# A change to a kernel

A Trainium2 kernel in Tile. Each change is traced through the code before it is run; then its result is given, and at the end why.

## The inputs

From the reference program:

~~~python
D_MODEL = 1024
BATCH = 1
SEQ = 1024
DEPTH = 1
N_META = 16
HGRN_HEAD_V = 128
HGRN_WIDTH = D_MODEL // 2
HGRN_HEADS = HGRN_WIDTH // HGRN_HEAD_V
HGRN_EXPAND = 128
HGRN_KDIM = HGRN_HEADS * HGRN_EXPAND
CHUNK = 64
POOL_WINDOWS = (2, 4, 8, 16)
POOL_GROUPS = len(POOL_WINDOWS)
POOL_WIDTH = D_MODEL // 2
POOL_GROUP_DIM = POOL_WIDTH // POOL_GROUPS
D_FF = 2816
CONV_WIDTH = 3
EPS = 1e-6
LOG_FLOOR = 1e-30
SPLITS = (HGRN_KDIM, HGRN_KDIM, HGRN_WIDTH, HGRN_WIDTH, POOL_WIDTH, D_MODEL, D_MODEL)
IN_COLS = sum(SPLITS)
kernel_name = "hybrid_hgrn2_pool_convffn_trunk"
_drawn_inputs = setup_inputs
def setup_inputs(seed: int = 0) -> dict:
    key = jax.random.key(seed)
    ks = jax.random.split(key, 24)
    nrm = lambda k, shape, s: jax.random.normal(k, shape, jnp.float32) * s
    gain = lambda k, shape: 1.0 + nrm(k, shape, 0.05)
    return {
        "x": nrm(ks[0], (BATCH, SEQ, D_MODEL), 1.0),
        "meta_tokens": nrm(ks[1], (N_META, D_MODEL), 1.0),
        "mix_norm_pre": gain(ks[2], (DEPTH, D_MODEL)),
        "mix_norm_post": gain(ks[3], (DEPTH, D_MODEL)),
        "w_in": nrm(ks[4], (DEPTH, D_MODEL, IN_COLS), D_MODEL ** -0.5),
        "hgrn_lower_bounds": nrm(ks[5], (DEPTH, HGRN_KDIM), 0.5),
        "hgrn_out_norm": gain(ks[6], (DEPTH, HGRN_WIDTH)),
        "w_branch_hgrn": nrm(ks[7], (DEPTH, HGRN_WIDTH, D_MODEL), HGRN_WIDTH ** -0.5),
        "pool_proj": nrm(ks[8], (DEPTH, POOL_GROUPS, POOL_GROUP_DIM, POOL_GROUP_DIM), POOL_GROUP_DIM ** -0.5),
        "pool_scale": gain(ks[9], (DEPTH, POOL_WIDTH)),
        "w_branch_pool": nrm(ks[10], (DEPTH, POOL_WIDTH, D_MODEL), POOL_WIDTH ** -0.5),
        "w_out": nrm(ks[11], (DEPTH, D_MODEL, D_MODEL), D_MODEL ** -0.5),
        "ffn_norm_pre": gain(ks[12], (DEPTH, D_MODEL)),
        "ffn_norm_post": gain(ks[13], (DEPTH, D_MODEL)),
        "ffn_w_gate": nrm(ks[14], (DEPTH, D_MODEL, D_FF), D_MODEL ** -0.5),
        "ffn_w_up": nrm(ks[15], (DEPTH, D_MODEL, D_FF), D_MODEL ** -0.5),
        "ffn_conv_w": nrm(ks[16], (DEPTH, CONV_WIDTH, D_FF), CONV_WIDTH ** -0.5),
        "ffn_conv_b": nrm(ks[17], (DEPTH, D_FF), 0.02),
        "ffn_w_down": nrm(ks[18], (DEPTH, D_FF, D_MODEL), D_FF ** -0.5),
    }
def setup_inputs(seed=0):
    import zlib
    import numpy as np
    out = dict(_drawn_inputs(seed))
    spreads = {}
    factors = {'ffn_conv_b': 4.908}
    for name, (base, spread) in spreads.items():
        noise = np.random.default_rng([zlib.crc32(name.encode()), seed]).standard_normal(out[name].shape)
        drawn = base * np.exp(spread * noise) if base else spread * noise
        out[name] = __import__('jax').numpy.asarray(drawn.astype(out[name].dtype))
    for name, factor in factors.items():
        out[name] = (out[name] * factor).astype(out[name].dtype)
    return out
~~~

## The kernel

This version passes the check below. Parts that the changes do not touch are left out, as marked.

~~~python
from contextlib import ExitStack
import concourse.bass as bass
import concourse.tile as tile
from concourse import mybir
from concourse.masks import make_identity
from concourse._compat import with_exitstack
F32 = mybir.dt.float32
F32R = mybir.dt.float32r
U8 = mybir.dt.uint8
AF = mybir.ActivationFunctionType
ALU = mybir.AluOpType
P = 128
D = 1024
SEQ = 1024
NM = 16
L = SEQ + NM
KD = D // P
HALO = 2
T0 = NM - HALO
TQ = L - T0
CW = TQ // 3
HEADS = 4
B = 32
NCH = 8
FF = 2816
KF = FF // P
POOL_WINDOWS = (2, 4, 8, 16)
EPS = 1e-6
LOG_FLOOR = 1e-30
LSPLIT = 2.0 ** -60
LUP = 2.0 ** 60
KT = 6
HT = 514
EARLY = 4
EARLY_F = 6
EARLY_G = 2
SUMS_AT = {5: (2,), 6: (2, 1), 8: (3,), 9: (1, 3), 10: (1, 4), 11: (4, 0), 12: (0, 0)}
FM_SLOTS = 24
NRAW = 3
ZA = 4
AHEAD = 3
ORDER = ("F0 c0 Q0 h0 F1 h0 c1 Q1 h0 h1 F2 h1 c2 h0 Q2 h1 h2 G2 h0 h1 h2 h0 F3 h0 h2 c3 PV0 h1 h2 h1 Q3 h3 h1 "
         "h3 h1 PV1 h3 sp0 PV2 h2 h3 sa1 sp1 sp2 PP0 h2 PV3 h2 h3 sp3 PP1 h0 G3 h3 PP2 h3 PP3 BB0 h2 BB1 BB2 "
         "sa2 BB3 h3 BB4 BB5 sa0 sa3 BA0 BA1 BB6 BA2 BB7 BA3 BA4 BA5 BA6 BA7")
TRUNC = False
CH_ALL = [(0, 348), (348, 346), (694, 346)]
CH_Q = [(0, CW), (CW, CW), (2 * CW, CW)]
@with_exitstack
def trunk_kernel(ctx: ExitStack, tc: tile.TileContext, x, meta_tokens, mix_norm_pre,
# ... lines 50 to 55 left out
    const = ctx.enter_context(tc.tile_pool(name="const", bufs=1))
    upool = ctx.enter_context(tc.tile_pool(name="upool", bufs=2))
    wst = ctx.enter_context(tc.tile_pool(name="wst", bufs=3))
    sm = ctx.enter_context(tc.tile_pool(name="sm", bufs=4))
    PSUM = bass.MemoryType.PSUM
    stage = {}
    def open_pool(key, bufs, space=bass.MemoryType.SB):
        stage[key] = ExitStack()
        cnt[0] += 1
        stage[key, "p"] = stage[key].enter_context(
            tc.tile_pool(name=f"{key}{cnt[0]}", bufs=bufs, space=space, reuse_waits="tile"))
    def close_pool(*keys):
        for key in keys:
            stage[key].close()
    dram = ctx.enter_context(tc.tile_pool(name="dram", bufs=1, space=bass.MemoryType.DRAM))
    def nm(s):
        cnt[0] += 1
        return f"{s}_{cnt[0]}"
    def slot(n, dtype=F32, name="s"):
        return stage["fm", "p"].tile([P, n], dtype, tag="fm", name=nm(name), padded_shape=[P, L])
    def ubig(dtype, name, n=KD * L):
        return upool.tile([P, n], dtype, tag="u", name=nm(name), padded_shape=[P, KD * L])
    def bank(name="ps"):
        return stage["ps", "p"].tile([P, 512], F32, tag="ps", name=nm(name))
    def pair(name):
        return stage["pf", "p"].tile([P, 1024], F32, tag="pf", name=nm(name))
    def pair_banks(name="pt"):
        t = pair(name)
        return t[:, :512], t[:, 512:]
    def wraw_tile():
        return wst.tile([P, 1024], F32, tag="wraw", name=nm("wraw"), bufs=NRAW)
    def small(shape, name, tag, bufs=4):
        return sm.tile(shape, F32, tag=tag, name=nm(name), bufs=bufs)
    def rr(a):
        return a.bitcast(F32)
    open_pool("fm", FM_SLOTS)
    open_pool("ps", 8, PSUM)
    eps_t = const.tile([P, 1], F32, name="eps_t")
    dve.memset(eps_t, EPS)
    act.activation(small([P, 1], "std", "ns"), eps_t, AF.Sqrt)
    ident = const.tile([P, P], F32, name="ident")
    make_identity(nc, ident)
    onesm = const.tile([P, P], F32, name="onesm")
    pool_e.memset(onesm, 1.0 / P)
    def gain_bc(src, name):
        t = slot(D, name=name)
        nc.sync.dma_start(t, src[0].partition_broadcast(P))
        return t
    def wsplit(src, n_k, n_c, eng=dve):
        raw = wst.tile([P, n_k * n_c], F32, tag="wraw", name=nm("wraw"), bufs=NRAW, padded_shape=[P, 1024])
        nc.sync.dma_start(raw.rearrange("p (k c) -> p k c", k=n_k), src)
        hi = wst.tile([P, n_k * n_c], F32R, tag="whi", name=nm("whi"), padded_shape=[P, 1024])
        lo = wst.tile([P, n_k * n_c], F32R, tag="wlo", name=nm("wlo"), padded_shape=[P, 1024])
        act.copy(hi, raw)
        eng.tensor_tensor(lo, raw, rr(hi), ALU.subtract)
        return (hi.rearrange("p (k c) -> p k c", k=n_k), lo.rearrange("p (k c) -> p k c", k=n_k))
    class Loader:
        def __init__(self, srcs, get=wsplit):
            self.srcs, self.get, self.got, self.at = srcs, get, [], 0
            self.ahead()
        def ahead(self):
            while len(self.got) < min(len(self.srcs), self.at + AHEAD):
                self.got.append(self.get(*self.srcs[len(self.got)]))
        def next(self):
            self.at += 1
            return self.got[self.at - 1]
    def wblock(w, k0, n_k, c0, n_c):
        return w[k0 * P : (k0 + n_k) * P, c0 : c0 + n_c].rearrange("(k p) c -> p k c", p=P)
    def mm3(ps, a, b, first, last):
        (ahi, alo), (bhi, blo) = a, b
        pe.matmul(ps, ahi, bhi, start=first, stop=False)
        pe.matmul(ps, ahi, blo, start=False, stop=False)
        pe.matmul(ps, alo, bhi, start=False, stop=last)
# ... lines 129 to 142 left out
    class Strassen:
        ORDER = ("P1", "P2", "P6", "P5", "P3", "P7", "P4")
        MOVING = dict(P1="b11", P2="b21", P3="b22", P4="t4", P5="t1", P6="t2", P7="t3")
        def __init__(self, units, run, early, quarters, span, put, whole, keep=None):
            self.units, self.run, self.early, self.bq = units, run, early, quarters
            self.span, self.put, self.whole, self.keep = span, put, whole, keep
            self.raws, self.sums, self.p1s, self.halves = {}, {}, {}, {}
            self.seq = []
            for e in range(0, early, 2):
                self.seq += [(e, "P1"), (e + 1, "P1"), (e, "P2"), (e + 1, "P2")]
            for u in run:
                self.seq += [(u, p) for p in self.ORDER if u >= early or p not in ("P1", "P2")]
            self.got, self.at, self.hand = [], 0, False
        def upto(self, n):
            self.ahead(n - self.at)
        def ahead(self, n):
            while len(self.got) < min(len(self.seq), self.at + n):
                i = len(self.got)
                if i % 2 == 0:
                    self.hi = wst.tile([P, 1024], F32R, tag="whi", name=nm("whi"))
                    self.lo = wst.tile([P, 1024], F32R, tag="wlo", name=nm("wlo"))
                hi, lo = (t[:, (i % 2) * 512 : (i % 2) * 512 + 512].rearrange("p (k c) -> p k c", k=4)
                          for t in (self.hi, self.lo))
                src = self.operand(*self.seq[i])
                act.copy(hi, src)
                dve.tensor_tensor(lo, src, rr(hi), ALU.subtract)
                self.got.append((hi, lo))
        def load_first(self, u, tile_=None):
            w, c = self.units[u]
            t = tile_ or wraw_tile()
            nc.sync.dma_start(t.rearrange("p (k c) -> p k c", k=KD), wblock(w, 0, KD, c, P))
            v = t.rearrange("p (k c) -> p k c", k=KD)
            self.raws[u, "first"] = (v[:, :4], v[:, 4:])
        def load_unit(self, u):
            if (u, "raw") in self.raws:
                return
            w, c = self.units[u]
            ab = []
            for h in range(2):
                t = wraw_tile()
                v = t.rearrange("p (k c) -> p k c", k=4)
                self.loaded = nc.sync.dma_start(v, wblock(w, 4 * h, 4, c, 2 * P))
                ab.append(v)
            a11, a21, a12, a22 = ab[0][:, :, :P], ab[0][:, :, P:], ab[1][:, :, :P], ab[1][:, :, P:]
            self.raws[u, "raw"] = (a11, a12, a22)
            sa, sb = slot(1024, name="swa"), slot(1024, name="swb")
            s1, s2, s3, s4 = (t[:, i * 512 : (i + 1) * 512].rearrange("p (k c) -> p k c", k=4)
                              for t in (sa, sb) for i in range(2))
            pool_e.tensor_tensor(s1, a21, a22, ALU.add)
            pool_e.tensor_tensor(s2, s1, a11, ALU.subtract)
            pool_e.tensor_tensor(s3, a11, a21, ALU.subtract)
            pool_e.tensor_tensor(s4, a12, s2, ALU.subtract)
            self.sums[u] = (s1, s2, s3, s4)
        def operand(self, u, p):
            if (u, "first") in self.raws and p in ("P1", "P2"):
                return self.raws[u, "first"][p == "P2"]
            if p in ("P1", "P2", "P4"):
                return self.raws[u, "raw"][("P1", "P2", "P4").index(p)]
            return self.sums[u][("P5", "P6", "P7", "P3").index(p)]
        def product(self, u, p, then=None):
            assert self.seq[self.at] == (u, p)
            x = pair(p)
            self.at += 1
            whi, wlo = self.got[self.at - 1]
            q = self.MOVING[p]
            c0, o0, n = self.span(u)
# ... lines 209 to 225 left out
        def half(self, key, i, n, name):
            if key not in self.halves:
                self.halves[key] = slot(2 * HT, name=name)
            return self.halves[key][:, i * HT : i * HT + n]
        def begin(self):
            self.load_first(0)
            self.load_first(1)
            self.ahead(4)
            self.load_first(2)
            self.load_first(3)
        def first(self, u):
            n = self.span(u)[2]
            key = (("e", u // 2), u % 2) if u < self.early else (("u", u), 0)
            self.p1s[u] = self.keep(u) if self.keep and u < self.early else self.half(*key, n, "p1")
            return (lambda: self.product(u, "P1", lambda x: act.copy(self.p1s[u], x)),
                    lambda: self.product(u, "P2", lambda x: self.put(u, 0, 0, self.p1s[u], x)))
        def start_pair(self, e):
            p = [self.first(e + i) for i in range(2)]
            if e + 2 >= self.early:
                self.load_unit(self.run[0])
            return p
        def rest(self, u):
            p1 = u2 = self.p1s[u]
            if self.keep and u < self.early:
                u2 = self.half(("u", u), 0, self.span(u)[2], "p1")
            dve.tensor_tensor(u2, p1, self.product(u, "P6"), ALU.add)
            x5 = self.product(u, "P5")
            self.put(u, 0, 1, u2, x5, self.product(u, "P3"))
            self.whole(u, 0)
            dve.tensor_tensor(u2, u2, self.product(u, "P7"), ALU.add)
            self.put(u, 1, 1, u2, x5)
            self.put(u, 1, 0, u2, self.product(u, "P4"))
            self.whole(u, 1)
        def finish(self):
            for i, u in enumerate(self.run):
                if i + 1 < len(self.run):
                    self.load_unit(self.run[i + 1])
                if u >= self.early:
                    for f in self.first(u):
                        f()
                self.rest(u)
    def halves_tmp(n):
        t = slot(8 * n, name=nm("tt"))
        return [t[:, i * 4 * n : (i + 1) * 4 * n].rearrange("p (k t) -> p k t", k=4) for i in range(2)]
    def parts(q, d, bq):
        n = 4 // len(bq[q])
        return [(slice(i * n, (i + 1) * n), t[:, :, d]) for i, t in enumerate(bq[q])]
    def put(q, src, d, eng, bq=None):
        for (ks, hi), (_, lo) in zip(parts(q + "h", d, bq or fq), parts(q + "l", d, bq or fq)):
            act.copy(hi, src[:, ks])
            eng.tensor_tensor(lo, src[:, ks], rr(hi), ALU.subtract)
    def row_rstd(ssq, rows, tag):
        std = small([P, 1], "std", tag + "s")
        act.activation(std[:rows], ssq[:rows], AF.Sqrt, bias=eps_t[:rows], scale=1.0 / D)
        rstd = small([P, 1], "rstd", tag + "r")
        dve.reciprocal(rstd[:rows], std[:rows])
        return rstd
    def norm_steps(row, rows, gbc):
        ssq = small([P, 1], "ssq", "nq")
        un = slot(D, name="un")
        act.activation(un[:rows], row[:rows], AF.Square, accum_out=ssq[:rows])
        rstd = row_rstd(ssq, rows, "n")
        yield un
        for j in range(2):
            n = slice(j * 512, (j + 1) * 512)
            dve.scalar_tensor_tensor(un[:rows, n], row[:rows, n], rstd[:rows], gbc[:rows, n], ALU.mult, ALU.mult)
            yield un
    def norm_rows(row, rows, gbc):
        return list(norm_steps(row, rows, gbc))[-1]
    def feature_steps(un, rows, uhi, ulo, t_at, more=None):
        for j in range(2):
            pt = bank("pt")
            for i in range(4):
                k = 4 * j + i
                pe.transpose(pt[:, i * rows : (i + 1) * rows], un[:rows, k * P : (k + 1) * P], ident[:rows, :rows])
            src = pt[:, : 4 * rows].rearrange("p (i t) -> p i t", i=4)
            h = uhi[:, 4 * j : 4 * j + 4, t_at : t_at + rows]
            act.copy(h, src)
            yield
            dve.tensor_tensor(ulo[:, 4 * j : 4 * j + 4, t_at : t_at + rows], src, rr(h), ALU.subtract)
            if more:
                more(j, src)
            yield
    def to_features(*args):
        for _ in feature_steps(*args):
            pass
# ... lines 312 to 314 left out
    WIN = w_in[0]
    CQ, CF, CI, CG, CV, CA, CB = 0, 512, 1024, 1536, 2048, 2560, 3584
    row_tiles = [(0, NM)] + [(NM + P * i, P) for i in range(NCH)]
    def load_row(t0, rows):
        row = slot(D, name="row")
        src = meta_tokens[:, :] if t0 == 0 else x[0, t0 - NM : t0 - NM + rows, :]
        nc.sync.dma_start(row[:rows], src)
        return row
    def load_wi(j):
        raw = slot(1024, name="wiraw")
        nc.sync.dma_start(raw.rearrange("p (k c) -> p k c", k=2), wblock(WIN, 2 * j, 2, CI, 512))
        return raw
# ... lines 327 to 333 left out
    NPR = 4 * KF + 3 * HEADS
    for at, n, src in ((0, 3 * KF, ffn_conv_w[0].rearrange("j (f p) -> (j f) p", p=P)),
                       (3 * KF, KF, ffn_conv_b[0].rearrange("(f p) -> f p", p=P)),
                       (4 * KF, HEADS, hgrn_lower_bounds[0].rearrange("(h p) -> h p", p=P)),
                       (4 * KF + HEADS, HEADS, hgrn_out_norm[0].rearrange("(h p) -> h p", p=P)),
                       (4 * KF + 2 * HEADS, HEADS, pool_scale[0].rearrange("(h p) -> h p", p=P))):
        nc.sync.dma_start(prow[at : at + n], src)
    par = const.tile([P, NPR], F32, name="par")
    cvw = par[:, : 3 * KF].rearrange("p (j f) -> p j f", j=3)
    cvb = par[:, 3 * KF : 4 * KF]
    lbt, ong, psc = (par[:, 4 * KF + i * HEADS : 4 * KF + (i + 1) * HEADS] for i in range(3))
    lb = const.tile([P, HEADS], F32, name="lb")
    oml = const.tile([P, HEADS], F32, name="oml")
    def params():
# ... lines 348 to 350 left out
        gam = const.tile([P, HEADS], F32, name="gam")
        gsum = const.tile([P, HEADS], F32, name="gsum")
        dve.tensor_tensor(gam, lbt, lbt, ALU.subtract)
        act.activation(gam, gam, AF.Exp)
        dve.reciprocal(gsum, gam)
        dve.tensor_tensor(gam, gam, gsum, ALU.mult)
        dve.tensor_tensor(lb, gam, gam, ALU.subtract)
        dve.tensor_scalar(lb, lb, 0.0, 1.0, ALU.max, ALU.min)
        dve.tensor_scalar(oml, lb, -1.0, 1.0, ALU.mult, ALU.add)
    ones1 = slot(P, name="ones1")
    dve.memset(ones1[:1], 1.0)
    g1 = slot(D, name="g1")
    junk_bank = bank("pj")
    def warm(n):
        for _ in range(n):
            pe.matmul(junk_bank[:, :P], onesm, ident, start=True, stop=True)
# ... lines 367 to 371 left out
    def split_wi(raw):
        if len(wi) < 3:
            hi, lo = (wst.tile([P, 1024], F32R, tag=t, name=nm(t)) for t in ("whi", "wlo"))
        else:
            hi, lo = slot(1024, F32R, "wihi"), slot(1024, F32R, "wilo")
        act.copy(hi, raw)
        dve.tensor_tensor(lo, raw, rr(hi), ALU.subtract)
        wi.append((hi, lo))
    def v_mm(ps, t0, k):
        hi, lo = wi[k // 2]
        c = slice((k % 2) * 512, (k % 2) * 512 + 512)
        mm3(ps[:, :], (uhi[:, k, t0 : t0 + P], ulo[:, k, t0 : t0 + P]), (hi[:, c], lo[:, c]), k == 0, k == KD - 1)
    def v_out(ps, t0):
        if t0 == 0:
            act.copy(vmeta[:NM], ps[:NM, :])
        else:
            v = slot(512, name="v")
            act.copy(v, ps)
            nc.sync.dma_start(vd[(t0 - NM) // P], v)
    uns = {}
    def v_norm(i):
        if i < len(vtiles):
            uns[i] = norm_rows(rows_in[i], vtiles[i][1], g1)
    t12 = {}
    def sums_of(t0):
        a = slice(t0 - 512, t0 - 512 + P)
        t1, t2 = t12[a.start] = halves_tmp(P)
        def more(j, src):
            if j == 0:
                dve.tensor_tensor(t1, src, rr(uhi[:, :4, a]), ALU.subtract)
                dve.tensor_tensor(t1, t1, rr(ulo[:, :4, a]), ALU.subtract)
            else:
                dve.tensor_tensor(t2, src, t1, ALU.subtract)
        return more
    def v_feat(i):
        if i < len(vtiles):
            t0, rows = vtiles[i]
            to_features(uns[i], rows, uhi, ulo, t0, sums_of(t0) if t0 >= NM + 5 * P else None)
    vd = dram.tile([NCH, P, 512], F32, name="vscr")
    vmeta = const.tile([P, 512], F32, name="vmeta")
    LEVELS = (2, 4, 8, 16)
    masks = {}
    mbase = const.tile([P, B], U8, name="mbase")
    mtmps = slot(P + len(LEVELS) * P // 2, name="mtmps")
    mtmp = mtmps[:, :P]
    def own_blocks(dst, src, n):
        for i in range(P // B):
            r = slice(i * B, (i + 1) * B)
            pool_e.tensor_copy(dst[r], src[r, i * n : (i + 1) * n])
    pool_e.memset(mtmp, 1.0)
    pool_e.affine_select(out=mtmp, in_=mtmp, compare_op=ALU.is_ge, fill=0.0, base=0,
# ... lines 423 to 426 left out
    for i, h in enumerate(LEVELS):
# ... lines 428 to 433 left out
        masks[h] = const.tile([P, B // 2], U8, name=f"mask{h}")
        own_blocks(masks[h], mt, B // 2)
    again = const.tile([P, L], U8, name="again")
# ... lines 437 to 439 left out
    def V(c, h):
        return heads[h]["v"][:, c * P : (c + 1) * P]
    def u_all(k, lo, n):
        return uhi[:, k, lo : lo + n], ulo[:, k, lo : lo + n]
    def u_q(k, lo, n):
        return uhi[:, k, T0 + lo : T0 + lo + n], ulo[:, k, T0 + lo : T0 + lo + n]
    def blocks(t, lo, h):
        return t[:, lo:L].rearrange("p (b two h) -> p b two h", two=2, h=h)
    heads = [dict() for _ in range(HEADS)]
    sgs = {}
    def post_f(h, pf):
        kk, b, f, f2 = slot(L, name="kk"), slot(L, name="b"), slot(L, name="f"), slot(L, name="f2")
        for (lo, n), ps in zip(CH_ALL, pf):
            act.activation(f[:, lo : lo + n], ps[:, :n], AF.Sigmoid)
            act.activation(kk[:, lo : lo + n], ps[:, :n], AF.Sigmoid, scale=-1.0)
        return lambda: chain_f(h, kk, b, f, f2)
    def chain_f(h, kk, b, f, f2):
        dve.tensor_scalar(f, f, oml[:, h : h + 1], lb[:, h : h + 1], ALU.mult, ALU.add)
        dve.tensor_scalar(f2, f, LOG_FLOOR, LSPLIT, ALU.max, ALU.min)
        dve.tensor_scalar(f, f, LSPLIT, None, ALU.max)
        act.activation(f2, f2, AF.Ln, scale=LUP)
        act.activation(f, f, AF.Ln)
        dve.tensor_tensor(f, f, f2, ALU.add)
        dve.tensor_tensor_scan(b, again, f, 0.0, ALU.mult, ALU.add)
        heads[h].update(kk=kk, b=b, f=f)
    def post_q(h, pq):
        q = slot(L, name="q")
        for (lo, n), ps in zip(CH_ALL, pq):
            act.activation(q[:, lo : lo + n], ps[:, :n], AF.Copy, scale=oml[:, h : h + 1])
        heads[h]["q"] = q
    def head_steps(h):
# ... lines 471 to 474 left out
        sc = slot(NCH * P, name="sc")
        scm = small([NM, NM], "scm", "scm", 2)
        pool_e.memset(sc, 0.0)
        near = small([P, NCH * B], "near", "near", 2)
        pool_e.memset(near, 0.0)
        pool_e.memset(scm, 0.0)
        def level_in(lv):
# ... lines 482 to 488 left out
            act.activation(db[:, :, 1, :], db[:, :, 1, :], AF.Exp)
            act.activation(db[:, :, 0, :], db[:, :, 0, :], AF.Exp, scale=-1.0)
            dve.tensor_tensor(db[:, :, 1, :], db[:, :, 1, :], blocks(q, lo, lv)[:, :, 1, :], ALU.mult)
            dve.tensor_tensor(db[:, :, 0, :], db[:, :, 0, :], blocks(kk, lo, lv)[:, :, 0, :], ALU.mult)
            return d
        def level_mm(lv, qk):
            ps = bank("sl")
            half = lv >= B
            for c in range(NCH):
# ... lines 498 to 504 left out
                for i in range(P // B):
                    own = qk[:, t + i * B : t + (i + 1) * B]
                    rhs = own.rearrange("p (b two h) -> p b two h", two=2, h=lv)[:, :, 1, :]
                    pe.matmul(ps[i * B : (i + 1) * B, c * B // 2 : (c + 1) * B // 2], own, rhs, start=True, stop=True)
            pm = None
            if 2 * lv <= NM:
# ... lines 511 to 514 left out
        def level_out(lv, ps, pm):
# ... lines 516 to 523 left out
            dve.copy_predicated(near.rearrange("p (c b two h) -> p c b two h", c=NCH, two=2, h=lv)[:, :, :, 1, :],
                                masks[lv].rearrange("p (o b h) -> p o b h", o=1, h=lv).to_broadcast([P, NCH, n // lv, lv]),
                                ps[:, : NCH * n].rearrange("p (c b h) -> p c b h", c=NCH, h=lv))
            if pm is not None:
                dve.copy_predicated(scm.rearrange("p (b two h) -> p b two h", two=2, h=lv)[:, :, 1, :],
                                    masks[lv][:NM, : NM // 2].rearrange("p (b h) -> p b h", h=lv),
# ... lines 530 to 538 left out
        act.activation(qs, b, AF.Exp)
        for t0, n, w in ((0, 1, NM), (NM, NCH, P)):
            bc = b[:, t0 : t0 + n * w].rearrange("p (c t) -> p c t", t=w)
            kc = kd[:, t0 : t0 + n * w].rearrange("p (c t) -> p c t", t=w)
            dve.tensor_tensor(kc, bc[:, :, w - 1 : w].to_broadcast([P, n, w]), bc, ALU.subtract)
        act.activation(kd, kd, AF.Exp)
        ebl = small([P, NCH], "ebl", "ebl", 2)
        act.activation(ebl.rearrange("p (c t) -> p c t", t=1),
                       b[:, NM:L].rearrange("p (c t) -> p c t", t=P)[:, :, P - 1 : P], AF.Exp)
        dve.tensor_tensor(kd, kd, kk, ALU.mult)
        dve.tensor_tensor(qs, qs, q, ALU.mult)
        e1 = slot(L, name="e1")
        lo2 = lf.rearrange("p (b two) -> p b two", two=2)[:, :, 1]
        act.activation(e1[:, : L // 2], lo2, AF.Exp)
        act.activation(e1[:, L // 2 :], lo2, AF.Exp, scale=-1.0)
        q2 = q.rearrange("p (b two) -> p b two", two=2)[:, :, 1]
        k2 = kk.rearrange("p (b two) -> p b two", two=2)[:, :, 1]
        dve.tensor_tensor(q2, q2, e1[:, : L // 2], ALU.mult)
        dve.tensor_tensor(k2, k2, e1[:, L // 2 :], ALU.mult)
        yield
        kt = slot(NCH * P, name="kt")
# ... lines 560 to 566 left out
        pe.transpose(pm[:NM, :P], kd[:, :NM], ident)
        ktm = small([NM, P], "ktm", "ktm", 2)
        act.copy(ktm, pm[:NM, :P])
        ps = bank("sb")
        for c in range(NCH):
            for i in range(P // B):
                own = slice(NM + c * P + i * B, NM + c * P + (i + 1) * B)
                pe.matmul(ps[i * B : (i + 1) * B, c * B : (c + 1) * B], kk[:, own], q[:, own], start=True, stop=True)
        near3 = near.rearrange("p (c t) -> p c t", c=NCH)
        dve.copy_predicated(near3, mbase.rearrange("p (o t) -> p o t", o=1).to_broadcast([P, NCH, B]),
# ... lines 577 to 588 left out
        for j in range(2):
# ... lines 590 to 594 left out
            for c in cs:
                i = c - 4 * j
                dve.scalar_tensor_tensor(st[:, (c + 1) * P : (c + 2) * P], st[:, c * P : (c + 1) * P],
                                         ebl[:, c : c + 1], ps[:, i * P : (i + 1) * P], ALU.mult, ALU.add)
        yield
        o, rs = slot(TQ, name="o"), slot(TQ, name="rs")
# ... lines 601 to 606 left out
        for j in range(2):
# ... lines 608 to 614 left out
            act.copy(o[:, HALO + j * 512 : HALO + (j + 1) * 512], ps)
        act.activation(rs, o, AF.Square)
        yield
        for lo, n in CH_Q:
            ps = bank("ms")
            pe.matmul(ps[:, :n], onesm, rs[:, lo : lo + n], start=True, stop=True)
            act.activation(rs[:, lo : lo + n], ps[:, :n], AF.Ln, bias=eps_t)
        act.activation(rs, rs, AF.Exp, scale=-0.5)
        dve.scalar_tensor_tensor(o, o, ong[:, h : h + 1], rs, ALU.mult, ALU.mult)
        sg = sgs[h]
        dve.tensor_tensor(o, o, sg, ALU.mult)
        heads[h] = dict(o=o)
    sgd = dram.tile([EARLY_G, P, TQ], F32, name="gscr")
    def post_g(h, pg):
        sg = slot(TQ, name="sg")
        for (lo, n), ps in zip(CH_Q, pg):
            act.activation(sg[:, lo : lo + n], ps[:, :n], AF.Sigmoid)
        if h < EARLY_G:
            nc.sync.dma_start(sgd[h], sg)
        else:
            sgs[h] = sg
    pooled, pin = {}, {}
    phi, plo = [None] * HEADS, [None] * HEADS
    def post_pv(g, pv):
        w = POOL_WINDOWS[g]
        vp, cur = slot(L, name="vp"), slot(L, name="cur")
        for (lo, n), ps in zip(CH_ALL, pv):
            act.copy(vp[:, lo : lo + n], ps[:, :n])
        dve.tensor_tensor_scan(cur[:, :w], vp[:, :w], vp[:, :w], 0.0, ALU.add, ALU.bypass)
        dve.tensor_tensor_scan(cur[:, w:], vp[:, w:], vp[:, : L - w], cur[:, w - 1 : w], ALU.add, ALU.subtract)
        pooled[g] = (cur, vp)
    def pool_split(g):
        w = POOL_WINDOWS[g]
        cur, vp = pooled[g]
        if w > T0 + 1:
            c1 = small([P, 1], "c1", "c1", 2)
            dve.tensor_reduce(c1, vp[:, 0 : T0 + 1], mybir.AxisListType.X, ALU.add)
            dve.tensor_scalar(cur[:, T0 : T0 + 1], c1, float(w) / (T0 + 1), None, ALU.mult)
        dve.scalar_tensor_tensor(cur[:, T0:L], cur[:, T0:L], 1.0 / w, vp[:, T0:L], ALU.mult, ALU.subtract)
        pin[g] = split(cur[:, T0:L], "pl")
    def split(src, name):
        hi, lo_ = slot(TQ, F32R, name + "h"), slot(TQ, F32R, name + "l")
        act.copy(hi, src)
        dve.tensor_tensor(lo_, src, rr(hi), ALU.subtract)
        return hi, lo_
    def post_pp(g, pp):
        a, b_ = slot(TQ, F32R, "phi"), slot(TQ, F32R, "plo")
        for (lo, n), ps in zip(CH_Q, pp):
            act.activation(a[:, lo : lo + n], ps[:, :n], AF.Copy, scale=psc[:, g : g + 1])
            dve.scalar_tensor_tensor(b_[:, lo : lo + n], ps[:, :n], psc[:, g : g + 1], rr(a[:, lo : lo + n]),
                                     ALU.mult, ALU.subtract)
        phi[g], plo[g] = a, b_
    sas, sbs, z = {}, {}, {}
    sd = dram.tile([2 * KD, P, TQ], F32, name="sscr")
    def put_gate(u, i, h, a, b, c=None):
        g = slot(HT, name="sg")
        dve.tensor_tensor(g, a, b, ALU.add)
        if c is not None:
            dve.tensor_tensor(g, g, c, ALU.add)
        act.activation(g, g, AF.Sigmoid)
        if h == 0:
            nc.sync.dma_start(sd[2 * u + i, :, :HT], g)
        else:
            nc.sync.dma_start(sd[2 * u + i, :, HT:], g[:, HALO:])
    def load_gate(d, b, m):
        d[m] = slot(TQ, name="sa")
        nc.sync.dma_start(d[m], sd[b * KD + m])
    def post_branch(d, m, qa):
        for (lo, n), ps in zip(CH_Q, qa):
            dve.tensor_tensor(d[m][:, lo : lo + n], d[m][:, lo : lo + n], ps[:, :n], ALU.mult)
    ahl = {}
    def a_x(k, lo, n):
        return ahl[k][0][:, lo : lo + n], ahl[k][1][:, lo : lo + n]
    def p_x(k, lo, n):
        return phi[k][:, lo : lo + n], plo[k][:, lo : lo + n]
# ... lines 690 to 708 left out
    gq = {}
    for q, i, t0 in (("b11", 0, T0), ("b21", 1, T0), ("b22", 1, T0 + 512)):
        for h, u in (("h", uhi), ("l", ulo)):
            gq[q + h] = [u[:, 4 * i : 4 * i + 4, t0 : t0 + HT]]
    def two_halves(q):
        for h in "hl":
            gq[q + h] = [slot(2 * HT, F32R, q + h).rearrange("p (k t) -> p k t", k=2) for _ in range(2)]
# ... lines 716 to 743 left out
    E = mybir.EngineType
# ... lines 745 to 829 left out
    def split_z(c, k):
        zc = slot(2 * CW, F32R, "zc")
        zh, zl = zc[:, :CW], zc[:, CW:]
        act.copy(zh, z[k][:, c * CW : (c + 1) * CW])
        dve.tensor_tensor(zl, z[k][:, c * CW : (c + 1) * CW], rr(zh), ALU.subtract)
        return zh, zl
    z0 = []
    gens, after = {}, {}
    for kind, i in order:
# ... lines 839 to 847 left out
        if kind == "h":
            if i not in gens:
                gens[i] = head_steps(i)
            next(gens[i], None)
# ... lines 852 to 860 left out
        after[kind, i] = post(banks)
# ... lines 862 to 867 left out
    hs = dram.tile([TQ, D], F32, name="hscr")
    close_pool("ps")
    open_pool("pf", 4, PSUM)
    Q = 4 * HT
# ... lines 872 to 876 left out
    def add_quarters(*names):
        for q in names:
            for h in "hl":
                fq[q + h] = [slot(2 * HT, F32R, q + h).rearrange("p (k t) -> p k t", k=2) for _ in range(2)]
    g2 = gain_bc(mix_norm_post, "g2")
    g3 = gain_bc(ffn_norm_pre, "g3")
    RT = CW // 3
    wlos = [dram.tile([P, D], F32, name=f"wlos{k}") for k in range(KD)]
    def wo_parts(c, k):
        if c == 0:
            hi, lo = wsplit(wblock(w_out[0], k, 1, 0, D), 1, D)
            pool_e.dma_start(wlos[k], rr(lo[:, 0]))
            return hi, lo
        raw = wraw_tile()
        nc.sync.dma_start(raw, w_out[0][k * P : (k + 1) * P])
        hi, lo = (wst.tile([P, D], F32R, tag=t, name=nm(t)) for t in ("whi", "wlo"))
        nc.sync.dma_start(rr(lo), wlos[k])
        act.copy(hi, raw)
        return [t.rearrange("p (k c) -> p k c", k=1) for t in (hi, lo)]
    turns = [list(range(KD)), [5, 6, 7, 4, 3, 2, 1, 0], [2, 1, 0, 3, 4, 5, 6, 7]]
    steps = [(c, k) for c in range(3) for k in turns[c]]
    def wo_step(c, k):
        i = steps.index((c, k))
        if c > 0 and i % KD < 3:
            return wo.got[max(j for j in range(i) if steps[j][1] == k)]
        return wo_parts(c, k)
# ... lines 903 to 905 left out
    def by_rows(move):
        for r in (slice(0, RT - HALO), slice(RT - HALO, RT)):
            move(r)
    def load_res(t0):
        row = slot(D, name="row2")
        if t0 == 0:
            nc.sync.dma_start(row[:HALO], meta_tokens[T0:NM, :])
            nc.sync.dma_start(row[HALO:RT], x[0, 0 : RT - HALO, :])
        else:
            by_rows(lambda r: nc.sync.dma_start(row[r], x[0, t0 - HALO + r.start : t0 - HALO + r.stop, :]))
        return row
    def t_tmp(n, name):
        return slot(n, name=nm(name))
    def to_quarters(un, t_at, banks):
        for j in range(2):
            for i in range(4):
                k = 4 * j + i
                pe.transpose(banks[j][:, i * RT : (i + 1) * RT], un[:RT, k * P : (k + 1) * P], ident[:RT, :RT])
        srcs = [b_[:, : 4 * RT].rearrange("p (k t) -> p k t", k=4) for b_ in banks]
        n1 = max(0, min(RT, HT - t_at))
        f = max(0, HT - HALO - t_at)
        n2 = RT - f
        yield
        if n1:
            for src, q in zip(srcs, ("b11", "b21")):
                put(q, src[:, :, :n1], slice(t_at, t_at + n1), dve)
        if n2 <= 0:
            return
        d = slice(t_at + f - (HT - HALO), t_at + RT - (HT - HALO))
        b12, b22 = (src[:, :, f:] for src in srcs)
        c12, c22 = halves_tmp(n2)
        act.copy(c12, b12)
        act.copy(c22, b22)
        yield
        t1, t2 = halves_tmp(n2)
        combine(dve, t1, c12, ALU.subtract, "b11", d)
        put_hi("t1", t1, d)
        dve.tensor_tensor(t2, c22, t1, ALU.subtract)
        put_hi("t2", t2, d)
        dve.tensor_tensor(c12, c22, c12, ALU.subtract)
        put_lo("t1", t1, d)
        put_lo("t2", t2, d)
        yield
        put_hi("b22", c22, d)
        put_hi("t3", c12, d)
        put_lo("b22", c22, d)
        put_lo("t3", c12, d)
        yield
        combine(dve, t2, t2, ALU.subtract, "b21", d)
        put_hi("t4", t2, d, -1.0)
        put_lo("t4", t2, d, -1.0)
    def put_hi(q, src, d, sign=1.0):
        for ks, hi in parts(q + "h", d, fq):
            act.activation(hi, src[:, ks], AF.Copy, scale=sign) if sign < 0 else act.copy(hi, src[:, ks])
    def put_lo(q, src, d, sign=1.0):
        for (ks, hi), (_, lo) in zip(parts(q + "h", d, fq), parts(q + "l", d, fq)):
            if sign < 0:
                dve.scalar_tensor_tensor(lo, src[:, ks], sign, rr(hi), ALU.mult, ALU.subtract)
            else:
                dve.tensor_tensor(lo, src[:, ks], rr(hi), ALU.subtract)
    def combine(eng, dst, src, op, q, d):
        for h in "hl":
            for ks, t in parts(q + h, d, fq):
                eng.tensor_tensor(dst[:, ks], src[:, ks], rr(t), op)
            src = dst
    rows, z_at = {}, {}
    def next_z(n):
        for i in range(len(z_at), min(len(z_at) + n, 3 * KD)):
            z_at[i] = split_z(*steps[i])
    def mix_tile(s_, w, x_, i):
        (whi, wlo), (zh, zl) = w, z_at[s_]
        k = s_ % KD
        t = slice(i * RT, (i + 1) * RT)
        for j in range(2):
            n = slice(j * 512, (j + 1) * 512)
            mm3(x_[:RT, n], (zh[:, t], zl[:, t]), (whi[:, 0, n], wlo[:, 0, n]), k == 0, k == KD - 1)
    class Rows:
        def __init__(self, c, tiles_):
            self.t0 = [c * CW + i * RT for i in range(3)]
            self.x, self.m, self.un, self.ssq = tiles_, [], [], []
        def take(self, i):
            m1, ssq = slot(D, name="m1"), small([P, 1], "ssq2", "mq", 6)
            junk = t_tmp(D, "junk")
            act.activation(junk[:RT], self.x[i][:RT], AF.Square, accum_out=ssq[:RT])
            dve.tensor_tensor(m1[:RT], self.x[i][:RT], g2[:RT], ALU.mult)
            self.m.append(m1)
            self.ssq.append(ssq)
        def add(self, i):
            m1, t0 = self.m[i], self.t0[i]
            rstd = row_rstd(self.ssq[i], RT, "m")
            dve.scalar_tensor_tensor(m1[:RT], m1[:RT], rstd[:RT], rows.pop(t0)[:RT], ALU.mult, ALU.add)
            by_rows(lambda r: nc.sync.dma_start(hs[t0 + r.start : t0 + r.stop, :], m1[r]))
        def norm(self, i):
            m1, ssq, un = self.m[i], small([P, 1], "ssq", "nq"), slot(D, name="un")
            act.activation(un[:RT], m1[:RT], AF.Square, accum_out=ssq[:RT])
            rstd = row_rstd(ssq, RT, "n")
            dve.scalar_tensor_tensor(un[:RT], m1[:RT], rstd[:RT], g3[:RT], ALU.mult, ALU.mult)
            self.un.append(un)
        def feat(self, i):
            return to_quarters(self.un[i], self.t0[i], pair_banks())
    def load_rows(c):
        rows.update({c * CW + i * RT: load_res(c * CW + i * RT) for i in range(3)})
    WD = ffn_w_down[0]
    KH = KF // 2
    ysum = [dram.tile([P, 7, 512], F32, name=f"ysum{k}") for k in range(KH)]
    wsum = [dram.tile([P, 4, 512], F32, name=f"wsum{k}") for k in range(KH)]
    def store_y(m):
        y, k = ya_[m], m % KH
        s3 = slot(512, name="ys")
        pool_e.tensor_tensor(s3, y[:, 0], y[:, 1], ALU.add)
        if m < KH:
            nc.sync.dma_start(ysum[k][:, 0:2], y)
            nc.sync.dma_start(ysum[k][:, 3:6], s3.rearrange("p (o t) -> p o t", o=1).to_broadcast([P, 3, 512]))
        else:
            nc.sync.dma_start(ysum[k][:, 6], y[:, 0])
            nc.sync.dma_start(ysum[k][:, 2], y[:, 1])
            pool_e.dma_start(ysum[k][:, 1:4:2], y[:, 1:2].to_broadcast([P, 2, 512]), accum_op=ALU.add)
            pool_e.dma_start(ysum[k][:, 5], s3, accum_op=ALU.add)
    def sum_w(k):
        up_, dn = (WD[(KH * j + k) * P : (KH * j + k + 1) * P].rearrange("p (j c) -> p j c", j=2) for j in range(2))
        with tc.issue_after(ffn.loaded.ins):
            nc.sync.dma_start(wsum[k][:, 0:2], up_)
            nc.sync.dma_start(wsum[k][:, 2:4], dn)
        for n, (d, src) in enumerate(((0, up_[:, 1]), (1, dn[:, 1]), (3, wsum[k][:, 0]), (2, wsum[k][:, 3]))):
            later.append((tick[0] + (1, 1, 2, 3)[n], wsum[k][:, d], src))
    later, tick = [], [0]
    def add_later(all_=False):
        tick[0] += 1
        for e in [e for e in later if all_ or e[0] <= tick[0]]:
            later.remove(e)
            pool_e.dma_start(e[1], e[2], accum_op=ALU.add)
    UNITS = ([(j, 0) for j in range(EARLY_F)] + [(j, 1) for j in range(EARLY_F)]
             + [(j, up) for j in range(EARLY_F, KF // 2) for up in range(2)])
    RUN = [u for e in range(EARLY_F) for u in (e, e + EARLY_F)] + list(range(2 * EARLY_F, len(UNITS)))
    def span(up):
        return (2, 0, HT - 2) if up else (0, 254, HT)
    gs, ya_ = {}, {}
    def gate_tile(m):
        if m not in gs:
            gs[m] = slot(2 * HT, name="g").rearrange("p (h t) -> p h t", h=2)
        return gs[m]
    def conv(m):
        if m not in ya_:
            ya_[m] = slot(SEQ, name="y").rearrange("p (h t) -> p h t", h=2)
        g, a = gs[m], ya_[m]
        n = HT - HALO
        dve.tensor_scalar(a, g[:, :, 2 : 2 + n], cvw[:, 2, m : m + 1], cvb[:, m : m + 1], ALU.mult, ALU.add)
        for j in (1, 0):
            dve.scalar_tensor_tensor(a, g[:, :, j : j + n], cvw[:, j, m : m + 1], a, ALU.mult, ALU.add)
        act.activation(a, a, AF.Gelu_apprx_tanh)
    def put_ffn(u, i, h, a, b, c=None):
        j, up = UNITS[u]
        m = 2 * j + i
        d = ffn.half(("u", u), 1, HT - HALO, "w") if up else gate_tile(m)[:, h]
        dve.tensor_tensor(d, a, b, ALU.add)
        if c is not None:
            dve.tensor_tensor(d, d, c, ALU.add)
        if up and m < KH:
            dve.scalar_tensor_tensor(ya_[m][:, h], d, -1.0, ya_[m][:, h], ALU.mult, ALU.mult)
        elif up:
            dve.tensor_tensor(ya_[m][:, h], ya_[m][:, h], d, ALU.mult)
    def whole_ffn(u, i):
        j, up = UNITS[u]
# ... lines 1069 to 1072 left out
        elif i == 0:
            sum_w(j)
        if not up:
            conv(m)
        if u == len(UNITS) - 2 and i == 1:
            for k in range(3):
                load_ops(0, k)
        if u == len(UNITS) - 1 and i == 0:
            preps[0] = prep(0, 0)
    ffn = Strassen([((ffn_w_up if up else ffn_w_gate)[0], 2 * j * P) for j, up in UNITS], RUN, EARLY_F, fq,
                   lambda u: span(UNITS[u][1]), put_ffn, whole_ffn,
                   lambda u: gate_tile(2 * UNITS[u][0])[:, 1])
    big, loads, preps, rot = [], {}, {}, [0]
    def next_rot():
        rot[0] += 1
        return rot[0] % 2
    def load_ops(s_, k):
# ... lines 1090 to 1093 left out
        if s_ == 3:
            t = loads[s_, k] = wst.tile([P, 1024], F32, tag="wlo", name=nm("yw"))
# ... lines 1096 to 1100 left out
        else:
            y, w = wst.tile([P, 1024], F32, tag="whi", name=nm("yt")), wraw_tile()
# ... lines 1103 to 1110 left out
    def cut(hi, lo, src):
        act.copy(hi, src)
        dve.tensor_tensor(lo, src, rr(hi), ALU.subtract)
    def prep(s_, k):
        if not big:
            big.append(ubig(F32, "acc", 8 * SEQ).rearrange("p (k c) -> p k c", k=8))
            big.append(ubig(F32R, "rot", 8 * SEQ).rearrange("p (k c) -> p k c", k=8))
        load_ops(s_, k)
        y, w = loads.pop((s_, k))
        i = next_rot()
        yh, yl, wh, wl = (big[1][:, 2 * j + i, :] for j in range(4))
        cut(wh, wl, w)
        cut(yh, yl, y)
        return [((yh[:, h], yl[:, h]), (wh[:, h], wl[:, h])) for h in (slice(0, 512), slice(512, 1024))]
    z_at.update(enumerate(z0))
    last, fs = None, []
    load_rows(0)
    with tc.manual_schedule(engines={E.PE, E.Activation, E.DVE, E.Pool}):
        for c in range(3):
            tiles_ = [pair("pm") for _ in range(3)]
            own = Rows(c, tiles_)
            for k in range(KD if c < 2 else KD - 3):
                w = wo.next()
                for i in range(3):
                    mix_tile(c * KD + k, w, tiles_[i], i)
                if k == KD - 1:
                    for i in range(3):
                        own.take(i)
                wo.ahead()
                next_z(1)
                if k == 0 and c > 0:
                    load_rows(c)
                if last:
                    if k < 2:
                        last.norm(k + 1)
                    if k in (1, 2, 3):
                        if c == 2 and k == 2:
                            add_quarters("t2", "t3", "t4")
                        fs.append(last.feat(k - 1))
                        for _ in range(4):
                            next(fs[-1], None)
            if c < 2:
                own.add(0)
                own.add(1)
                own.norm(0)
                own.add(2)
                last = own
        def mix_last(i):
            for k in range(KD - 3, KD):
                mix_tile(2 * KD + k, ws[k - KD + 3], tiles_[i], i)
        def first(u):
            act.copy(ffn.p1s[u], ffn.product(u, "P1"))
        def second(u):
            return lambda x=ffn.product(u, "P2"): ffn.put(u, 0, 0, ffn.p1s[u], x)
        ffn.hand = True
        for u in range(EARLY_F):
            ffn.p1s[u] = None
        for u in range(3):
            ffn.load_first(u)
        ws = [wo.next() for _ in range(3)]
        f = []
        mix_last(0)
        own.take(0)
        own.add(0)
        mix_last(1)
        own.take(1)
        own.norm(0)
        ffn.upto(2)
        own.add(1)
        mix_last(2)
        own.take(2)
        own.norm(1)
        for u in range(2):
            ffn.p1s[u] = ffn.keep(u)
        first(0)
        f.append(own.feat(0))
        next(f[0])
        next(f[0])
        own.add(2)
        ffn.upto(4)
        ffn.load_first(3)
        ffn.load_first(4)
        next(f[0])
        first(1)
        f.append(own.feat(1))
        next(f[1])
        own.norm(2)
        next(f[1])
        g = [second(0)]
        f.append(own.feat(2))
        next(f[2])
        ffn.upto(6)
        next(f[1])
        next(f[2])
        g.append(second(1))
        g[0]()
        ffn.upto(8)
        next(f[2])
        next(f[0])
        next(fs[-2], None)
        next(fs[-1], None)
        ffn.load_first(5, slot(1024, name="raw"))
        ffn.load_unit(RUN[0])
        for u in range(2, 4):
            ffn.p1s[u] = ffn.keep(u)
            first(u)
        g[1]()
        g.append(second(2))
        next(f[1])
        ffn.upto(10)
        g.append(second(3))
        g[2]()
        next(f[2])
        for u in range(4, 6):
            ffn.p1s[u] = ffn.keep(u)
        first(4)
        next(f[0], None)
        g[3]()
        ffn.upto(12)
        first(5)
        next(f[1], None)
        g.append(second(4))
        next(f[2], None)
        g[4]()
        g.append(second(5))
        ffn.upto(14)
        g[5]()
        ffn.hand = False
    with tc.manual_schedule(engines={E.Pool}):
        ffn.finish()
        add_later(True)
    close_pool("pf")
    open_pool("ps", 8, PSUM)
    g4 = gain_bc(ffn_norm_post, "g4")
    ssq4 = const.tile([P, 2, NCH], F32, name="ssq4")
    NT = NCH // 2
    def acc(i):
        return [big[0][:, 2 * i + t // 2, (t % 2) * 512 : (t % 2) * 512 + 512] for t in range(NT)]
    u2, c21, c12, c11 = (acc(i) for i in range(4))
    c22 = u2
    def multiply(banks, ops, first, last, tiles=range(NT)):
        (yh, yl), (wh, wl) = ops
        for t in tiles:
            tt = slice(t * P, (t + 1) * P)
            mm3(banks[t], (yh[:, tt], yl[:, tt]), (wh, wl), first, last)
    def prep_last(k, hold):
        load_ops(3, k)
        if hold:
            hi, lo = slot(1024, F32R, "yh"), slot(1024, F32R, "yl")
        else:
            i = next_rot()
            hi, lo = big[1][:, i, :], big[1][:, 2 + i, :]
        cut(hi, lo, loads.pop((3, k)))
        held[k] = (hi[:, :512], lo[:, :512]), (hi[:, 512:], lo[:, 512:])
    items = [(s_, k) for s_ in range(3) for k in range(KH)]
    held = {}
    def ahead(at):
        for i in range(at, min(at + 3, len(items))):
            load_ops(*items[i])
        if at < len(items):
            preps[at] = prep(*items[at])
    hrow = {}
    def load_h(t):
        hrow[t] = slot(D, name="hrow")
        nc.sync.dma_start(hrow[t], hs[HALO + t * P : HALO + (t + 1) * P, :])
    def half_norm(src, t, j):
        act.activation(junk, src, AF.Square, accum_out=ssq4[:, j, t : t + 1])
        dve.tensor_tensor(src, src, g4[:, j * 512 : (j + 1) * 512], ALU.mult)
        if j == 1:
            dve.tensor_scalar(ssq4[:, 1, t : t + 1], ssq4[:, 1, t : t + 1], 1.0 / D, EPS, ALU.mult, ALU.add)
    def finish(t, left, right):
        std = small([P, 1], "std", "fstd")
        act.activation(std, ssq4[:, 0, t : t + 1], AF.Sqrt, bias=ssq4[:, 1, t : t + 1], scale=1.0 / D)
        rstd = small([P, 1], "rstd", "frstd")
        dve.reciprocal(rstd, std)
        row = hrow[t]
        for j, src in enumerate((left, right)):
            n = slice(j * 512, (j + 1) * 512)
            dve.scalar_tensor_tensor(row[:, n], src, rstd, row[:, n], ALU.mult, ALU.add)
            nc.sync.dma_start(out[0, t * P : (t + 1) * P, n], row[:, n])
    early = [(k, True) for k in list(range(KT, KH - 2)) + list(range(KT))]
    ahead(1)
    for s_ in range(3):
        banks = [[bank("pd") for _ in range(NT)] for _ in range(2)]
        for k in range(KH):
            at = s_ * KH + k
            for b_, o_ in zip(banks, preps.pop(at)):
                multiply(b_, o_, k == 0, k == KH - 1)
            ahead(at + 2)
            if at >= 3 and early and at % 3 == 0:
                load_ops(3, early[0][0])
            if at >= 3 and early and at % 3 == 1:
                prep_last(*early.pop(0))
            if s_ == 2 and k in (KH - 6, KH - 4):
                for t in ((0, 1) if k == KH - 6 else (2, 3)):
# ... lines 1306 to 1310 left out
        for t in range(NT):
# ... lines 1312 to 1318 left out
            else:
                dve.scalar_tensor_tensor(c22[t], c12[t], -1.0, pa[t], ALU.mult, ALU.subtract)
                dve.tensor_tensor(c21[t], c21[t], pa[t], ALU.add)
    banks = [bank("pd") for _ in range(NT)]
    junk = bank("junk")
    for n, k in enumerate(range(KT, KH)):
        if n == 0:
# ... lines 1326 to 1328 left out
            prep_last(KH - 1, False)
        multiply(banks, held.pop(k), n == 0, False)
        if n < NT:
            half_norm(c22[n], NT + n, 1)
# ... lines 1333 to 1344 left out
_INS = ["x", "meta_tokens", "mix_norm_pre", "mix_norm_post", "w_in", "hgrn_lower_bounds", "hgrn_out_norm",
        "w_branch_hgrn", "pool_proj", "pool_scale", "w_branch_pool", "w_out", "ffn_norm_pre", "ffn_norm_post",
        "ffn_w_gate", "ffn_w_up", "ffn_conv_w", "ffn_conv_b", "ffn_w_down"]
_OUTS = [((1, SEQ, D), "float32")]
def kernel(**inputs):
# ... lines 1350 to 1356 left out
    for name in _INS:
        a = _np.ascontiguousarray(inputs[name])
        arrays[f"in_{name}_dram"] = a
        args.append(nc.dram_tensor(f"in_{name}_dram", a.shape, _mybir.dt.from_np(a.dtype), kind="ExternalInput").ap())
    for i, (shape, dtype) in enumerate(_OUTS):
        dt = _mybir.dt.from_np(_np.dtype(dtype))
        args.append(nc.dram_tensor(f"out_{i}_dram", shape, dt, kind="ExternalOutput").ap())
# ... lines 1364 to 1369 left out
~~~

## The check

Each version is built for the chip and then run in the instruction-level simulator with its race detector on. The run must end, and the outputs must be finite and agree with the reference within bounds. A version can fail by a data race, a semaphore race, a deadlock, NaN or inf, wrong values, a read of memory that it has not written, or a refusal by the build. The simulator fills memory that was never written with NaN and refuses most reads of bytes that still belong to an earlier tile. Tile gives a tile its slot at its first write; tiles of one tag take their slots in the order in which the code first writes them, while other ready work may be reordered; a deadlock over slots is found when the kernel is built. The race detector takes semaphore waits and drains, with what follows from them, as order. Queue order serves between TensorE's matmuls and transposes, except in the row-tile case below; on another engine it does not order a compute instruction's write after an earlier compute instruction's read, whatever the distance. It also counts as data races, when nothing orders them, two engines on one PSUM bank and 32-partition quadrant, reads included; two matmuls from different row tiles of one tiling mode into one bank and quadrant; and two Pool instructions in which different Q7 cores both read or both write the same 16 partitions, the cores being counted from each operand's start partition. A wait on an engine's compute instruction covers its earlier compute instructions. Most reads of SBUF or PSUM bytes last written under another tensor's name are refused, padding included.

## Change 1, to the kernel above

~~~diff
--- before.py
+++ after.py
@@ -982,25 +982,35 @@
     class Rows:
         def __init__(self, c, tiles_):
             self.t0 = [c * CW + i * RT for i in range(3)]
-            self.x, self.m, self.un, self.ssq = tiles_, [], [], []
+            self.x, self.m, self.s1, self.un, self.s2 = tiles_, [], [], {}, {}
+        def std(self, ssq, tag):
+            std = small([P, 1], "std", tag)
+            act.activation(std[:RT], ssq[:RT], AF.Sqrt, bias=eps_t[:RT], scale=1.0 / D)
+            return std
         def take(self, i):
             m1, ssq = slot(D, name="m1"), small([P, 1], "ssq2", "mq", 6)
             junk = t_tmp(D, "junk")
             act.activation(junk[:RT], self.x[i][:RT], AF.Square, accum_out=ssq[:RT])
             dve.tensor_tensor(m1[:RT], self.x[i][:RT], g2[:RT], ALU.mult)
             self.m.append(m1)
-            self.ssq.append(ssq)
+            self.s1.append(self.std(ssq, "ms"))
+        def scaled(self, dst, std, by, op):
+            rstd = small([P, 1], "rstd", "nr")
+            dve.reciprocal(rstd[:RT], std[:RT])
+            dve.scalar_tensor_tensor(dst[:RT], self.m[self.at][:RT], rstd[:RT], by[:RT], ALU.mult, op)
         def add(self, i):
-            m1, t0 = self.m[i], self.t0[i]
-            rstd = row_rstd(self.ssq[i], RT, "m")
-            dve.scalar_tensor_tensor(m1[:RT], m1[:RT], rstd[:RT], rows.pop(t0)[:RT], ALU.mult, ALU.add)
+            m1, t0, self.at = self.m[i], self.t0[i], i
+            self.scaled(m1, self.s1[i], rows.pop(t0), ALU.add)
             by_rows(lambda r: nc.sync.dma_start(hs[t0 + r.start : t0 + r.stop, :], m1[r]))
+        def square(self, i):
+            ssq, un = small([P, 1], "ssq", "nq"), slot(D, name="un")
+            act.activation(un[:RT], self.m[i][:RT], AF.Square, accum_out=ssq[:RT])
+            self.un[i], self.s2[i] = un, self.std(ssq, "ns")
         def norm(self, i):
-            m1, ssq, un = self.m[i], small([P, 1], "ssq", "nq"), slot(D, name="un")
-            act.activation(un[:RT], m1[:RT], AF.Square, accum_out=ssq[:RT])
-            rstd = row_rstd(ssq, RT, "n")
-            dve.scalar_tensor_tensor(un[:RT], m1[:RT], rstd[:RT], g3[:RT], ALU.mult, ALU.mult)
-            self.un.append(un)
+            if i not in self.un:
+                self.square(i)
+            self.at = i
+            self.scaled(self.un[i], self.s2[i], g3, ALU.mult)
         def feat(self, i):
             return to_quarters(self.un[i], self.t0[i], pair_banks())
     def load_rows(c):
@@ -1187,14 +1197,15 @@
         next(f[0])
         next(f[0])
         own.add(2)
+        own.square(2)
         ffn.upto(4)
         ffn.load_first(3)
         ffn.load_first(4)
+        own.norm(2)
         next(f[0])
         first(1)
         f.append(own.feat(1))
         next(f[1])
-        own.norm(2)
         next(f[1])
         g = [second(0)]
         f.append(own.feat(2))
@@ -1206,20 +1217,20 @@
         g[0]()
         ffn.upto(8)
         next(f[2])
+        g[1]()
         next(f[0])
-        next(fs[-2], None)
-        next(fs[-1], None)
         ffn.load_first(5, slot(1024, name="raw"))
         ffn.load_unit(RUN[0])
         for u in range(2, 4):
             ffn.p1s[u] = ffn.keep(u)
             first(u)
-        g[1]()
         g.append(second(2))
         next(f[1])
+        next(fs[-2], None)
         ffn.upto(10)
         g.append(second(3))
         g[2]()
+        next(fs[-1], None)
         next(f[2])
         for u in range(4, 6):
             ffn.p1s[u] = ffn.keep(u)
~~~

### Trace

1. The diff, hunk by hunk.
 - `Rows.__init__`: lists `s1`, dicts `un`, `s2`; a helper `std` allocates a [P,1] tile, tag "ms" or "ns", bufs 4.
 - `take`: issues the Sqrt at once and keeps `s1`.
 - `scaled`: reciprocal into tag "nr", then the product on DVE, from `self.m[self.at]`.
 - `add`: uses `scaled`; tag "mr" disappears.
 - `square`/`norm`: the Square and Sqrt are split from the scaling; `un` takes an "fm" slot in `square`.
 - Hand schedule: `own.square(2)` after `own.add(2)`; `own.norm(2)` after `load_first(4)`.
 - Hand schedule: `g[1]()` moves up; `next(fs[-2], None)` and `next(fs[-1], None)` move below the `first(2)`, `first(3)` loop ("fm" slots, operand t4).

2. Small tags. "ms": `take` 0, 1, 2 write three tiles before `add(0)` reads the first; three live of four. "ns": `square(2)` holds one, and no other "ns" tile comes before `norm(2)`. "nr" is used at once each time. "mq" and "nq" release at the Sqrt. These close.

3. Values in `scaled`. In `add(i)`, dst is `m1`, in0 is `self.m[i]`, the same tile element for element, by the residual row, op add: the old formula. In `norm(i)`, dst is `un`, in0 is `m[i]`, op mult by g3: formerly in0 was also `m1`. `self.at` is set just before each call. `last` and `own` are different objects, so neither overwrites the other's `at`. SBUF fp32 operands on DVE remain legal. Closed.

4. Does `un[2]` exist before its transposes? `own.square(2)`, then `own.norm(2)`, precede `f.append(own.feat(2))`, whose first `next` transposes `un[:RT, ...]`. Closed.

5. `g[1]()` earlier: it puts `p1s[1]` plus the P2 product of unit 1 into `gate_tile(2)[:, 0]`. `first(1)` wrote `p1s[1]`, and `second(1)` already issued the product. The pair tile is released sooner. The product order `(0,P1),(1,P1),(0,P2),(1,P2),...` is unchanged, so the assert holds.

6. Is t4 complete before its reader? MOVING gives `P4="t4"`, and P4 occurs only in `rest`, reached from `ffn.finish()`. Both moved `next` calls still precede that. Values close; what remains is how long their temporaries stay alive.

7. What do the suspended generators hold? RT = 342/3 = 114. For c=1, t0 = 342, 456, 570. In the c=2 loop `last.feat(k - 1)` appends these three, each advanced four times. Row 342: f = 170, n2 = -56, so it returns early. Row 456: f = 56, n2 = 58; row 570: n2 = 114. For these two the fourth `next` ends at the last yield; the fifth runs `combine(dve, t2, t2, ...)`, `put_hi("t4", ...)`, `put_lo("t4", ...)`. So `t1, t2 = halves_tmp(n2)`, one "fm" slot for each, stays live in `fs[-2]` and `fs[-1]` until the moved calls.

8. Does "fm" with `FM_SLOTS = 24` still suffice? Persistent: `add_quarters("t2", "t3", "t4")` makes 3 operands × (h, l) × 2 tiles = 12 slots. The other four operands, b11, b21, b22 and t1, need 8 × 2056 columns, which matches two `ubig` tiles of 8320; the lines that place them are left out, so this is inferred.
 For own, t0 = 684, 798, 912, so n1 = 0, f = 0, n2 = 114 in each. The second `next` takes slot c (`c12, c22`), the third takes slot tt (`t1, t2`), the fourth releases c, and the fifth releases tt.

9. Count in the passing order at `first(3)`. Quarters 12. The fs temporaries are already gone. tt0, tt1, tt2: 3. c0 is released by the fourth `next(f[0])`; c1 and c2: 2. `load_first(5, slot(1024, name="raw"))`: 1. `load_unit(RUN[0])`: swa and swb, 2. Gate tiles m = 0, 2, 4, 6: 4. Total 12+3+2+1+2+4 = 24, exactly the pool. Later, c1 and c2 go before gates 8 and 10 arrive: 24 again. That agreement supports the inference about the quarters.

10. The same count in the changed order. Just before the `for u in range(2, 4)` loop: quarters 12, fs temporaries 2, gates 0 and 2 make 2, tt0..tt2 3, c1 and c2 2, raw 1, swa and swb 2. Total 24. Then `first(2)` does `act.copy(ffn.p1s[u], ffn.product(u, "P1"))` into the new gate tile m=4, the 25th, and `first(3)` writes m=6, the 26th.

11. Can something already issued release a slot first? Each holder is examined.
 - raw is last read for (5, P2), item 11 of `seq`, cut at `ffn.upto(12)`: later.
 - swa feeds `operand` at `ffn.upto(14)`, swb in `rest`: later.
 - c1 and c2 are released by the fourth `next(f[1])` and `next(f[2])`: both later, with ACT copies in `put_hi("b22", ...)`.
 - tt0..tt2 need fifth `next` calls: later still.
 - The fs temporaries need the moved calls, now after `second(2)` and, for `fs[-1]`, after `g[2]()`; their `put_hi("t4", ...)` runs on ACT.
 - Gates 0 and 2 and the quarters serve `finish`.
 Nothing earlier frees a slot.

12. Could ACT run the releasing copies ahead of the gate copy? The section lies under `tc.manual_schedule(engines={E.PE, E.Activation, E.DVE, E.Pool})`, which by its form keeps code order on those engines. With that order kept, the blocked copy holds every later ACT copy. All releases of the two c slots and of the two fs temporaries include ACT reads behind it. This is a cycle: the gate copy waits for a slot, and the slot waits for an instruction behind the gate copy on ACT.

13. Was the earlier `un[2]` also a problem? At `square(2)`: quarters 12, fs 2, un1, un2, gate 0, c0, plus g3 and m1(2) make 20, below 24 even with tt0 and gate 2 added. Outstanding row DMAs drain without a compute engine. This closes, unlike step 10.

14. Forecast. The arithmetic of the norms is preserved, and order through t4 holds. The decisive fault is the longer life of two "fm" temporaries: the passing order filled all 24 slots exactly, and the changed order asks for a 25th at `first(2)` with every release behind it on ACT. The build should report a slot deadlock before any run. The remaining doubt is the unprinted placement of quarters, and whether the manual schedule is as strict as its name says.

Verdict before the run: it deadlocks (chance of passing: 5 in 100).

### Result

The version deadlocked.

~~~text
DeadlockException: Deadlock detected!
Tile wraw_1055_7933 (needed by I-7934, InstDMACopy from kernel.py::184) is waiting for a slot of tag 'wraw' of pool 'wst' (bufs=3); all of that tag's slots are held by wraw_1010_7486, wraw_1033_7648, wraw_1054_7931.
Tile t4l_949_7201 (needed by I-7746, InstTensorScalarPtr from kernel.py::963) is waiting for a slot of tag 'fm' of pool 'fm1' (bufs=24); all of that tag's slots are held by g_1036_7656, g_1038_7683, g_997_7428, g_998_7429, raw_1031_7644, swa_1034_7650, swb_1035_7651, t2h_938_7190, t2h_939_7191, t2l_940_7192, t2l_941_7193, t3h_942_7194, t3h_943_7195, t3l_944_7196, t3l_945_7197, t4h_946_7198, t4h_947_7199, t4l_948_7200, tt_1012_1013_7491, tt_1022_1023_7580, tt_1024_1025_7591, tt_1029_1030_7626, tt_953_954_7218, tt_962_963_7274.
If the tiles on a line above must be live at the same time, raise bufs= for their tag or give some of them another tag.
  line 1375, in kernel: with _tile.TileContext(nc, schedule_with_timeline_sim=True) as tc:
~~~

## Trying a fix

Step 10 counts 12 quarter slots too early: a tile takes its slot at its first write, and the t4 tiles are first written in the fifth `next`. At `first(3)` the count is therefore 22, and both gates fit. `next(f[1])` then frees c1, leaving 21. The moved `next(fs[-2], None)` writes t4h_946, t4h_947 and t4l_948, filling 24: 11 quarters, 4 gates, raw, swa, swb, two old temporaries, tt_1012, tt_1022, tt_1029 and c2, which is tt_1024. t4l_949 is the 25th. c2 is freed only by the fourth `next(f[2])`, behind it. The wraw line follows: wraw_1010 awaits later cuts. A repair must free c2 before t4 opens; putting both fs calls after `next(f[2])` does so without restoring their early place.

~~~diff
--- before.py
+++ after.py
@@ -1227,10 +1227,10 @@
         g.append(second(2))
         next(f[1])
-        next(fs[-2], None)
         ffn.upto(10)
         g.append(second(3))
         g[2]()
+        next(f[2])
+        next(fs[-2], None)
         next(fs[-1], None)
-        next(f[2])
         for u in range(4, 6):
             ffn.p1s[u] = ffn.keep(u)
~~~

After `next(f[2])` the count is 20: t2 and t3 take 8, old temporaries 2, tt0 to tt2 3, gates 4, raw, swa and swb 3. The four t4 tiles then make exactly 24, and the two fs calls leave 22. Gates 8 and 10 each arrive at 23. The operands are still complete before `finish`, and no PSUM allocation moves. The remaining risk is the zero margin at t4 or a later fault hidden by this deadlock; a pass is likely. Chance of passing: 86 in 100.

The patched version passed the check.

The pass confirms that freeing c2 before t4 opens removes the deadlock and the wraw wait with it; the patched version was not run on a chip. It cures the fault. Given up is the earlier place of both fs calls among the later steps. Leaving `next(fs[-2], None)` where change 1 put it and moving `next(f[2])` up ahead of it is an untested alternative. "A repair must free c2" is too strict: by the same count, any one slot fewer in use before `t4l_949` is written would serve. "Gates 8 and 10 each arrive at 23": gate 10 makes 22, since `ffn.upto(12)` cuts raw first.

## Why change 1 failed

The rule, stated by the check, is that a tile gets its slot at its first write, so a suspended generator can take new slots when it resumes. Before the change both fs calls came ahead of raw, swa, swb and the gates of units 2 and 3. The t4 tiles then found room, and both old temporaries went early.

On a chip. The build stops while the instructions are being ordered, so no program exists and nothing reaches a chip.

The trace in hindsight. The forecast was right, with the right pool and moved calls but the wrong blocked tile. Step 7 found the prolonged temporaries.
Step 8 "12 slots": eight are held until t4 is written.
Step 10 "Total 24": the total before the loop is 20.
Step 12 "the blocked copy holds every later ACT copy": no gate copy blocks; a `put_lo` on DVE does.
Step 13 "quarters 12" and "20": 8 and 16 on its own list.
Step 14 "a 25th at `first(2)`": the 25th comes in `next(fs[-2], None)`.
Step 9's 24 at `first(3)` recounts correctly, but its "24 again" does not: without c1 and c2 the count is 22, gate 8 makes 23, and the fifth `next(f[0], None)` and `ffn.upto(12)` free tt0 and raw before gate 10 is written. The message settles that t2, t3 and t4 use "fm"; step 8 had inferred only the `ubig` placement of the other operands, whose lines are left out.

To carry over. When a generator's step is moved in a hand-ordered section, count the slots it newly takes at its first writes as well as those held until it runs, and recount the tag from the old point to the new one.
